# A change to a kernel

A Trainium2 kernel in Tile for eight cores. Each change is traced through the code before it is run; then its result is given, and at the end why.

## The inputs

From the reference program:

~~~python
D_MODEL = 1024
BATCH = 1
SEQ = 1024
DEPTH = 1
DN_HEAD_DIM = 128
DN_WIDTH = D_MODEL // 2
DN_HEADS = DN_WIDTH // DN_HEAD_DIM
SHORT_CONV = 4
GLA_VAL_DIM = 128
GLA_WIDTH = D_MODEL - DN_WIDTH
GLA_HEADS = GLA_WIDTH // GLA_VAL_DIM
GLA_KEY_DIM = GLA_VAL_DIM // 2
GLA_GATE_RANK = 16
GLA_TAU = 16.0
MIX_WIDTH = DN_WIDTH + GLA_WIDTH
IN_SPLITS = (DN_WIDTH, DN_WIDTH, DN_WIDTH, DN_WIDTH, DN_HEADS, DN_HEADS,
             GLA_HEADS * GLA_KEY_DIM, GLA_HEADS * GLA_KEY_DIM, GLA_WIDTH, GLA_WIDTH, GLA_GATE_RANK)
IN_WIDTH = sum(IN_SPLITS)
CHUNK = 64
D_FF = 2816
FFN_CONV = 3
ALPHA = (2.0 * DEPTH) ** 0.25
BETA_INIT = (8.0 * DEPTH) ** -0.25
EPS = 1e-6
kernel_name = "hybrid_deltanet_gla_convffn_deepnorm_adaln"
_first_inputs = setup_float32
_narrow_inputs = setup_float32
~~~

The reference program's inputs, by name, type and shape, before any split over the cores:

~~~text
x: bfloat16 [1, 1024, 1024]
c: bfloat16 [1, 1024]
ln0_g: bfloat16 [1024]
ln0_b: bfloat16 [1024]
w_ada: bfloat16 [1, 1024, 6144]
b_ada: bfloat16 [1, 6144]
w_in: bfloat16 [1, 1024, 3608]
dn_conv: bfloat16 [1, 4, 1536]
dn_a_log: bfloat16 [1, 4]
dn_dt_bias: bfloat16 [1, 4]
dn_norm_g: bfloat16 [1, 128]
gla_w_gate2: bfloat16 [1, 16, 256]
gla_b_gate: bfloat16 [1, 256]
gla_norm_g: bfloat16 [1, 128]
w_o: bfloat16 [1, 1024, 1024]
ln1_g: bfloat16 [1, 1024]
ln1_b: bfloat16 [1, 1024]
ffn_w_up: bfloat16 [1, 1024, 5632]
ffn_conv: bfloat16 [1, 3, 5632]
ffn_conv_b: bfloat16 [1, 5632]
ffn_w_down: bfloat16 [1, 2816, 1024]
ln2_g: bfloat16 [1, 1024]
ln2_b: bfloat16 [1, 1024]
~~~

## The kernel

This version passes the check below. Parts that the changes do not touch are left out, as marked.

~~~python
import numpy as np
import ml_dtypes
import concourse.bass as bass
from concourse import mybir
BF = mybir.dt.bfloat16
F32 = mybir.dt.float32
AF = mybir.ActivationFunctionType
ALU = mybir.AluOpType
AX = mybir.AxisListType
GROUPS = [list(range(8))]
ALPHA = 2.0 ** 0.25
EPS = 1e-6
NFF = 22
def input_shard_spec():
    r8 = ("core_a", "core_b", "hbm")
    hd = ("core_b", "hbm")
    return {
        "c": (None, r8),
        "w_ada": (None, r8, None),
        "dn_a_log": (None, hd),
        "gla_w_gate2": (None, None, hd),
        "gla_b_gate": (None, hd),
    }
LIMIT = 206 * 1024
LIFE = {
    "cf": (0, 1), "id0": (0, 9), "dum": (0, 0), "acs": (0, 0), "cb": (0, 7), "wupA": (0, 6), "wupB": (1, 6), "wdn": (5, 7), "wo": (0, 5),
    "r0T": (0, 5), "zg": (3, 4), "g2b": (0, 9), "b2b": (0, 9), "gtb": (0, 9),
    "wada": (0, 1), "xs": (0, 0), "xh": (0, 0), "xn": (0, 0), "xnh": (0, 0), "xr": (0, 4), "hT": (0, 2),
    "v1": (0, 0), "v2": (0, 0), "v3": (0, 4), "wqkv": (0, 1), "wgqk": (0, 2), "wzvg": (0, 2), "wgt": (0, 0),
    "ng": (0, 3), "diag": (0, 2), "gT": (0, 2), "ya": (0, 0), "sp": (0, 1), "laU": (0, 1), "dec": (0, 1),
    "dinc": (0, 3), "dstr": (0, 2), "E1": (0, 1), "E2": (0, 2), "E3": (0, 3), "E4": (0, 2), "pre": (0, 2),
    "KT": (1, 3), "QT": (1, 3), "K": (1, 3), "Q": (1, 3), "V": (1, 3), "vg": (0, 4), "sz": (0, 1),
    "qdm": (0, 3), "qd": (0, 4), "qg": (0, 4), "kdm": (0, 3), "gkT": (0, 3), "gkd": (0, 3), "gat": (0, 4),
    "Sx": (1, 4), "gS": (1, 3), "gSb": (1, 4), "sq": (1, 2), "sqT": (1, 2), "szv": (0, 3), "ez": (3, 3), "orow": (3, 4), "dfT": (3, 4), "gSin": (2, 4), "rxg": (2, 4), "kd": (1, 3), "vk": (1, 3), "deG": (1, 3),
    "N": (2, 2), "att": (2, 4), "SP": (3, 4), "rx": (3, 4), "Sin": (4, 4), "junk": (4, 4), "oz": (4, 4),
    "send": (4, 4), "recv": (4, 4), "oT": (4, 5), "dgt": (0, 0),
    "vv": (5, 5), "ony": (5, 5), "mean": (5, 5), "msq": (5, 5), "var": (5, 5), "rstd": (5, 5), "xc": (5, 5), "xt": (5, 6),
    "h1": (5, 6), "x1T": (5, 7), "act": (6, 7), "x1": (7, 7), "y2": (7, 7), "fin": (7, 8), "allo": (8, 8),
    "X4": (2, 3), "u": (3, 4), "nw": (3, 3), "AT": (3, 3), "QeT": (3, 4), "QPT": (3, 4),
}
def _consts():
    i = np.arange(128)
    r, c = i[:, None], i[None, :]
    up = (r <= c).astype(np.float32)
    gt = (r > c).astype(np.float32)
    one = np.ones((128, 128), np.float32)
    mid = np.broadcast_to((r <= 63), (128, 128)).astype(np.float32)
    f32 = np.concatenate(
        [up, gt, one, -(up - mid) / 16.0, -up / 16.0, -gt / 16.0], axis=1
    ).astype(np.float32)
    ident = np.eye(128, dtype=np.float32)
    def bd(k):
        return ((r // k) == (c // k)).astype(np.float32)
    masks = [ident, up, (r < c).astype(np.float32), bd(8)]
    for k in (8, 16, 32, 64):
        masks.append(-(bd(2 * k) - bd(k)) * up)
    b16 = np.concatenate(masks, axis=1).astype(ml_dtypes.bfloat16)
    fl = np.zeros((8, 128, 2), np.float32)
    for p in range(8):
        fl[p, :, 0] = 1.0 if p >= 4 else 0.0
        fl[p, :, 1] = 1.0 if p > 0 else 0.0
    return f32, b16, fl
def kernel(tc, ins, outs):
    nc = tc.nc
    f32np, b16np, flnp = _consts()
    f32_d = nc.inline_tensor(f32np, name="cf32")
    b16_d = nc.inline_tensor(b16np, name="cb16")
    id_d = nc.inline_tensor(np.eye(128, dtype=np.float32).astype(ml_dtypes.bfloat16), name="cid")
    fl_d = nc.inline_tensor(flnp, name="cflag")
    pid = nc.partition_id()
    s = pid // 4
    h = pid % 4
    x = ins["x"][0]
    w_in = ins["w_in"][0].rearrange("(k p) n -> p k n", p=128)
    with tc.sbuf_pool(name="pers", bufs=1) as P, tc.psum_pool(name="ps", bufs=4) as PP:
        placed = []
        def ps(dt=F32, tag="mm"):
            return PP.tile([128, 2048 // (4 if dt == F32 else 2)], dt, name=tag, tag=tag)
        def pf(dt=F32):
            return ps(dt, "fl")
        def sb(name, shape, dt=BF, life=None):
            b, d = life or LIFE.get(name, (0, 9))
            n = 1
            for v_ in shape[1:]:
                n *= v_
            n = -(-n * (4 if dt == F32 else 2) // 32) * 32
            off = 0
            for o_, sz_, b_, d_ in sorted(placed):
                if b <= d_ and b_ <= d and off + n > o_ and o_ + sz_ > off:
                    off = o_ + sz_
            assert off + n <= LIMIT, (name, off, n, sorted(placed))
            placed.append((off, n, b, d))
            return P.tile(shape, dt, name=name, offset=off)
        cf = sb("cf", [128, 768], F32)
        cb = sb("cb", [128, 8, 128])
        ident = sb("id0", [128, 128])[:]
        flag = sb("flag", [128, 2], F32)
        U, LG, ONE = cf[:, 0:128], cf[:, 128:256], cf[:, 256:384]
        UMU = cf[:, 384:640]
        LG16 = cf[:, 640:768]
        m_inc, m_str, m_bd8 = cb[:, 1, :], cb[:, 2, :], cb[:, 3, :]
        halfm = sb("halfm", [128, 8], F32)
        halfp = sb("halfp", [128, 4], F32)
        epst = sb("epst", [128, 1], F32)
        wupA = sb("wupA", [128, 4, 5632])
        wupB = sb("wupB", [128, 4, 5632])
        wdn = sb("wdn", [128, NFF, 1024])
        wo = sb("wo", [128, 8, 1024])
        r0T = sb("r0T", [128, 8, 130])
        zg = sb("zg", [128, 4, 2, 128])
        cv1 = sb("cv1", [128, 124], F32)
        cv2 = sb("cv2", [128, 100], F32)
        cv3 = sb("cv3", [128, 44], F32)
        modA = sb("modA", [128, 16], F32)
        modB = sb("modB", [128, 32], F32)
        def after(inst, others):
            inst = getattr(inst, "ins", inst)
            for o_ in others:
                tc.add_manual_dep(inst, getattr(o_, "ins", o_).name, mybir.DependencyInfo(mybir.DependencyClass.NoSync, mybir.DependencyReason.DATA), reason="table order")
        def table(name, others):
            after(nc.scalar.preload_act_table_set(name), others)
        exps, silus = [], []
        table("natural_log_exp_and_others", [])
        wada = sb("wada", [128, 6144])
        ccol = sb("ccol", [128, 1])
        xs = sb("xs", [128, 4, 1024])
        xh = sb("xh", [5, 1024])
        v1 = sb("v1", [64, 128])
        v1b = sb("v1b", [60, 128], life=(0, 0))
        v2 = sb("v2", [100, 128])
        v3 = sb("v3", [44, 128])
        wqkv = sb("wqkv", [128, 3, 8, 128])
        wgqk = sb("wgqk", [128, 2, 8, 64])
        wzvg = sb("wzvg", [128, 8, 384])
        wgt = sb("wgt", [128, 8, 24])
        wg2 = sb("wg2", [16, 64])
        gb = sb("gb", [1, 64])
        dtb = sb("dtb", [1, 4])
        alog = sb("alog", [128, 1])
        ng = sb("ng", [128, 2, 128])
        q1, q2 = nc.sync, nc.scalar
        def rows(name):
            return ins[name].rearrange("o (j p) -> (o j) p", p=128) if len(ins[name].shape) == 2 else ins[name].rearrange("(j p) -> j p", p=128)
        nc.gpsimd.memset(halfm[:], -0.5)
        nc.gpsimd.memset(halfp[:], 0.5)
        nc.gpsimd.memset(epst[:], EPS)
        dum = sb("dum", [128, 512])
        nc.vector.memset(dum[:], 0.0)
        nc.gpsimd.dma_start(out=v1[0:48, :], in_=rows("b_ada"))
        nc.gpsimd.dma_start(out=v1[48:56, :], in_=rows("ln0_g"))
        nc.gpsimd.dma_start(out=v1[56:64, :], in_=rows("ln0_b"))
        nc.gpsimd.dma_start(out=wg2[:], in_=ins["gla_w_gate2"][0])
        nc.gpsimd.dma_start(out=gb[:], in_=ins["gla_b_gate"][:, :])
        nc.gpsimd.dma_start(out=dtb[:], in_=ins["dn_dt_bias"][:, :])
        q2.dma_start(out=ccol[:], in_=ins["c"].rearrange("o p -> p o"))
        q1.dma_start(out=xh[0:3, :], in_=x[509:512, :])
        q1.dma_start(out=xh[3:5, :], in_=x[bass.ds((pid * 128 + 1022) % 1024, 2), :])
        for c in range(2):
            q1.dma_start(out=xs[:, c, :], in_=x[bass.ds(s * 512 + c * 128, 128), :])
        q1.dma_start(out=wada[:, 0:2048], in_=ins["w_ada"][0][:, 0:2048])
        for c in range(2, 4):
            q1.dma_start(out=xs[:, c, :], in_=x[bass.ds(s * 512 + c * 128, 128), :])
        q2.dma_start(out=ident, in_=id_d[:, :])
        def warm(n, src=None):
            pt = pf()
            for _ in range(n):
                nc.tensor.matmul(pt[:], dum[:, 0:128], dum[:] if src is None else src, start=True, stop=True)
        warm(8)
        b_adaT = cv1[:, 0:48]
        g0, b0 = cv1[:, 48:56], cv1[:, 56:64]
        g1, b1 = cv1[:, 64:72], cv1[:, 72:80]
        fcb = cv1[:, 80:124]
        gT = sb("gT", [25, 512], F32)
        rhs2 = sb("rhs2", [25, 72], F32)
        nc.gpsimd.memset(gT[:], 1.0)
        brow = sb("brow", [1, 72], F32)
        nc.gpsimd.memset(rhs2[:], 0.0)
        nc.gpsimd.memset(brow[:], 0.0)
        nc.gpsimd.tensor_scalar(rhs2[0:16, 0:64], wg2[:], -1.0, None, op0=ALU.mult)
        nc.gpsimd.tensor_copy(rhs2[0:24, 64:68], ident[0:24, 16:20])
        nc.gpsimd.tensor_scalar(rhs2[0:24, 68:72], ident[0:24, 20:24], -1.0, None, op0=ALU.mult)
        nc.gpsimd.tensor_scalar(brow[:, 0:64], gb[:], -1.0, None, op0=ALU.mult)
        nc.gpsimd.tensor_copy(brow[:, 64:68], dtb[:])
        nc.sync.dma_start(out=rhs2[24:25, :], in_=brow[:])
        with tc.manual_schedule(engines={mybir.EngineType.PE, mybir.EngineType.DVE, mybir.EngineType.Activation}):
            ce = sb("ce", [128, 4], F32)
            cond = sb("cond", [128, 1])
            nc.scalar.activation(ce[:, 0:1], ccol[:], AF.Exp, scale=-1.0)
            nc.vector.tensor_scalar(ce[:, 1:2], ce[:, 0:1], 1.0, None, op0=ALU.add)
            nc.vector.reciprocal(ce[:, 2:3], ce[:, 1:2])
            nc.vector.tensor_tensor(cond[:], ccol[:], ce[:, 2:3], op=ALU.mult)
            xn = sb("xn", [128, 4, 1024])
            xnh = sb("xnh", [5, 1024])
            st = sb("st", [128, 3, 2, 6], F32)
            mv = sb("mv", [128, 4, 2], F32)
            hst = sb("hst", [5, 6], F32)
            acs = sb("acs", [128, 1024])
            rs = sb("rs", [128, 4], F32)
            lnv = sb("lnv", [128, 4], F32)
            def act_stats(src, n, mean, ssq, sm):
                nc.scalar.activation(acs[0:n, :], src, AF.Identity, accum_out=sm)
                nc.scalar.activation(mean, sm, AF.Copy, scale=-1.0 / 1024)
                nc.scalar.activation(acs[0:n, :], src, AF.Square, bias=mean, accum_out=ssq)
            act_stats(xh[:], 5, hst[:, 0:1], hst[:, 1:2], hst[:, 2:3])
            nc.scalar.activation(hst[:, 3:4], hst[:, 1:2], AF.Ln, scale=1.0 / 1024, bias=epst[0:5])
            nc.scalar.activation(hst[:, 4:5], hst[:, 3:4], AF.Exp, scale=-0.5)
            nc.gpsimd.tensor_scalar(xnh[:], xh[:], hst[:, 0:1], hst[:, 4:5], op0=ALU.add, op1=ALU.mult)
            def ada(j0, j1, name, gate, gate2=None):
                n = j1 - j0
                pt = ps()
                for j in range(j0, j1):
                    nc.tensor.matmul(pt[:, j - j0:j - j0 + 1], wada[:, j * 128:(j + 1) * 128], cond[:], start=True, stop=True)
                mine = sb("mine" + name, [128, n], F32, life=(0, 5))
                every = sb("every" + name, [128, 8, n], F32, life=(0, 5))
                nc.vector.tensor_copy(mine[:], pt[:, 0:n])
                if gate2 is not None:
                    nc.vector.tensor_copy(gate2, mine[:, 0:1])
                with tc.collective(replica_groups=GROUPS, shared_outs=[every[:]], sems=1) as cc:
                    cc.remote_dma_broadcast_einops(every[:], mine[:], remote_sem=cc.sems[0], repeat="R p f -> S p R f")
                    if gate is not None:
                        nc.gpsimd.tensor_copy(gate, mine[:, 0:1])
                    cc.wait_inc(cc.sems[0], 16, acquire=[every[:]])
                return every
            for c in range(2):
                for i in range(2):
                    nc.vector.bn_stats(st[:, c, i, :], xs[:, c, i * 512:(i + 1) * 512])
                nc.vector.bn_aggr(mv[:, c, :], st[:, c, :, :])
            nc.scalar.activation(lnv[:, 0:2], mv[:, 0:2, 1:2].rearrange("p a o -> p (a o)"), AF.Ln, bias=epst[:])
            nc.scalar.activation(rs[:, 0:2], lnv[:, 0:2], AF.Exp, scale=-0.5)
            warm(4, xs[:, 0, 0:512])
            warm(4, xs[:, 1, 0:512])
            evA = ada(0, 16, "A", None, wqkv[:, 1, 0, 0:1])
            nc.gpsimd.dma_start(out=v1b[0:8, :], in_=rows("ln1_g"))
            nc.gpsimd.dma_start(out=v1b[8:16, :], in_=rows("ln1_b"))
            nc.gpsimd.dma_start(out=v1b[16:60, :], in_=rows("ffn_conv_b"))
            for t in range(4):
                nc.gpsimd.dma_start(
                    out=v2[88 + 3 * t:91 + 3 * t, :],
                    in_=ins["dn_conv"][0, t, :].rearrange("(q h p) -> h q p", q=3, p=128)[bass.ds(h, 1), :, :].rearrange("o q p -> (o q) p"),
                )
            nc.gpsimd.dma_start(out=v2[0:88, :], in_=ins["ffn_conv"][0, 0:2, :].rearrange("t (j p) -> (t j) p", p=128))
            pcv = pf(BF)
            nc.tensor.transpose(pcv[:, 0:64], v1[0:64, :], ident[0:64, 0:64])
            nc.vector.tensor_copy(cv1[:, 0:64], pcv[:, 0:64])
            warm(2, xs[:, 2, 0:512])
            warm(2, xs[:, 3, 0:512])
            q1.dma_start(out=wgt[:, :, 0:16], in_=w_in[:, :, 3592:3608])
            q1.dma_start(out=wgt[:, :, 16:24], in_=w_in[:, :, 2048:2056])
            for i in range(2):
                q1.dma_start(out=wqkv[:, 1, 4 * i:4 * i + 4], in_=w_in[:, 4 * i:4 * i + 4, bass.ds(h * 128 + 512, 128)])
            q1.dma_start(out=cf[:], in_=f32_d[:, :])
            q1.dma_start(out=alog[:], in_=ins["dn_a_log"][:, :].to_broadcast((128, 1)))
            q1.dma_start(out=flag[:], in_=fl_d[bass.ds(pid, 1), :, :].rearrange("o p f -> (o p) f"))
            q1.dma_start(out=wqkv[:, 0], in_=w_in[:, :, bass.ds(h * 128, 128)])
            q1.dma_start(out=wqkv[:, 2], in_=w_in[:, :, bass.ds(h * 128 + 1024, 128)])
            for i, off in enumerate((1536, 3080, 2568)):
                q1.dma_start(out=wzvg[:, :, i * 128:(i + 1) * 128], in_=w_in[:, :, bass.ds(h * 128 + off, 128)])
            q1.dma_start(out=cb[:], in_=b16_d.rearrange("p (a b) -> p a b", b=128))
            for i in range(2):
                q1.dma_start(out=wgqk[:, i], in_=w_in[:, :, bass.ds(h * 64 + 2056 + 256 * i, 64)])
            q1.dma_start(out=wada[:, 2048:6144], in_=ins["w_ada"][0][:, 2048:6144])
            q1.dma_start(out=v3[:], in_=ins["ffn_conv"][0, 2, :].rearrange("(j p) -> j p", p=128))
            q1.dma_start(out=ng[:, 0, :], in_=ins["dn_norm_g"][:, :].to_broadcast((128, 128)))
            q1.dma_start(out=ng[:, 1, :], in_=ins["gla_norm_g"][:, :].to_broadcast((128, 128)))
            for i in range(2):
                nc.vector.bn_stats(st[:, 2, i, :], xs[:, 2, i * 512:(i + 1) * 512])
            nc.vector.bn_aggr(mv[:, 2, :], st[:, 2, :, :])
            for c in range(2):
                nc.vector.tensor_scalar(xn[:, c, :], xs[:, c, :], mv[:, c, 0:1], rs[:, c:c + 1], op0=ALU.subtract, op1=ALU.mult)
            act_stats(xs[:, 3, :], 128, mv[:, 3, 0:1], mv[:, 3, 1:2], lnv[:, 3:4])
            nc.scalar.activation(lnv[:, 2:3], mv[:, 2, 1:2], AF.Ln, bias=epst[:])
            nc.scalar.activation(rs[:, 2:3], lnv[:, 2:3], AF.Exp, scale=-0.5)
            nc.vector.tensor_scalar(xn[:, 2, :], xs[:, 2, :], mv[:, 2, 0:1], rs[:, 2:3], op0=ALU.subtract, op1=ALU.mult)
            nc.scalar.activation(lnv[:, 3:4], mv[:, 3, 1:2], AF.Ln, scale=1.0 / 1024, bias=epst[:])
            nc.scalar.activation(rs[:, 3:4], lnv[:, 3:4], AF.Exp, scale=-0.5)
            ptk = [ps(BF) for _ in range(4)]
            pwm = pf()
            def trn(c):
                for k in range(8):
                    nc.tensor.transpose(ptk[k // 2][:, (k % 2) * 512 + c * 128:(k % 2) * 512 + (c + 1) * 128], xn[:, c, k * 128:(k + 1) * 128], ident)
            trn(0)
            trn(1)
            pcv2 = pf(BF)
            nc.tensor.transpose(pcv2[:, 0:60], v1b[:], ident[0:60, 0:60])
            nc.tensor.transpose(pcv2[:, 128:228], v2[:], ident[0:100, 0:100])
            trn(2)
            pth = pf(BF)
            pth3 = pth[:, 0:64].rearrange("p (k f) -> p k f", f=8)
            for k in range(8):
                nc.tensor.transpose(pth3[:, k, 0:5], xnh[:, k * 128:(k + 1) * 128], ident[0:5, 0:5])
            for _ in range(2):
                nc.tensor.matmul(pwm[:], dum[:, 0:128], xn[:, 2, 0:512], start=True, stop=True)
            nc.vector.tensor_copy(cv2[:], pcv2[:, 128:228])
            nc.vector.tensor_copy(cv1[:, 64:124], pcv2[:, 0:60])
            nc.vector.tensor_scalar(xn[:, 3, :], xs[:, 3, :], mv[:, 3, 0:1], rs[:, 3:4], op0=ALU.add, op1=ALU.mult)
            trn(3)
            sumA = sb("sumA", [128, 16], F32)
            nc.vector.tensor_reduce(sumA[:], evA[:].rearrange("p r j -> p j r"), axis=AX.X, op=ALU.add)
            nc.vector.tensor_tensor(modA[:], sumA[:], b_adaT[:, 0:16], op=ALU.add)
            S1 = sb("S1", [128, 8], F32)
            B1 = sb("B1", [128, 8], F32)
            t8 = sb("t8", [128, 8], F32)
            nc.vector.tensor_scalar(t8[:], modA[:, 8:16], 1.0, None, op0=ALU.add)
            nc.vector.tensor_tensor(S1[:], g0, t8[:], op=ALU.mult)
            nc.vector.tensor_tensor(t8[:], b0, t8[:], op=ALU.mult)
            nc.vector.tensor_tensor(B1[:], t8[:], modA[:, 0:8], op=ALU.add)
            hT = sb("hT", [128, 8, 512])
            hTh = sb("hTh", [128, 8, 4])
            def bc8(ap, n):
                return ap.unsqueeze(2).to_broadcast((128, 8, n))
            for k in range(8):
                if k in (0, 3, 6):
                    nc.scalar.activation(hT[:, k, :], ptk[k // 2][:, (k % 2) * 512:(k % 2) * 512 + 512], AF.Identity, bias=B1[:, k:k + 1], scale=S1[:, k:k + 1])
                else:
                    nc.vector.tensor_scalar(hT[:, k, :], ptk[k // 2][:, (k % 2) * 512:(k % 2) * 512 + 512], S1[:, k:k + 1], B1[:, k:k + 1], op0=ALU.mult, op1=ALU.add)
            xhT = sb("xhT", [128, 8, 5], F32)
            nc.vector.tensor_copy(xhT[:], pth3[:, :, 0:5])
            th = sb("th", [128, 8, 3], F32)
            nc.vector.tensor_tensor(th[:], xhT[:, :, 0:3], bc8(S1[:], 3), op=ALU.mult)
            nc.vector.tensor_tensor(hTh[:, :, 0:3], th[:], bc8(B1[:], 3), op=ALU.add)
        def f4(t):
            return t.rearrange("p c f -> p (c f)")
        def bc4(m, n=128):
            return m.unsqueeze(1).to_broadcast((m.shape[0], 4, n))
        diag = sb("diag", [128, 12, 128])
        for i in (1, 0, 2):
            for j in range(4):
                nc.gpsimd.tensor_scalar(diag[:, 3 * j + i, :], ident, cv2[:, 88 + 3 * j + i:89 + 3 * j + i], None, op0=ALU.mult)
        xr = sb("xr", [128, 1024])
        nc.gpsimd.tensor_copy(xr[:], xn[:, bass.ds(h, 1), :].rearrange("p o f -> p (o f)"))
        pre = sb("pre", [128, 3, 516])
        def proj(i):
            pt = pf()
            for k in range(8):
                nc.tensor.matmul(pt[:], wqkv[:, i, k, :], hT[:, k, :], start=k == 0, stop=k == 7)
            if i:
                nc.vector.tensor_copy(pre[:, i, 4:516], pt[:])
            else:
                nc.scalar.copy(pre[:, i, 4:516], pt[:])
        vg = sb("vg", [128, 4, 128])
        zraw = sb("szv", [128, 4, 256])
        ez = sb("ez", [128, 4, 256], F32)
        def zvg(c):
            pt = pf()
            for k in range(8):
                nc.tensor.matmul(pt[:, 0:384], hT[:, k, c * 128:(c + 1) * 128], wzvg[:, k, :], start=k == 0, stop=k == 7)
            nc.vector.tensor_copy(vg[:, c, :], pt[:, 256:384])
            nc.vector.tensor_copy(zraw[:, c, :], pt[:, 0:256])
        KT = sb("KT", [128, 512])
        QT = sb("QT", [128, 512])
        K = sb("K", [128, 4, 128])
        Q = sb("Q", [128, 4, 128])
        V = sb("V", [128, 4, 128])
        def convT(i, dT):
            pt = pf()
            for j in range(4):
                nc.tensor.matmul(pt[:], diag[:, 3 * j + i, :], pre[:, i, 1 + j:513 + j], start=j == 0, stop=j == 3)
            silus.append(nc.scalar.activation(dT[:], pt[:], AF.Silu))
        def convR(i, dR):
            pt = pf()
            for c in range(4):
                for j in range(4):
                    nc.tensor.matmul(pt[:, c * 128:(c + 1) * 128], pre[:, i, 1 + j + 128 * c:129 + j + 128 * c], diag[:, 3 * j + i, :], start=j == 0, stop=j == 3)
            silus.append(nc.scalar.activation(f4(dR[:]), pt[:], AF.Silu))
        ssn = sb("ssn", [128, 2, 4], F32)
        rn = sb("rn", [128, 2, 4], F32)
        ri = sb("ri", [128, 4], F32)
        cs = sb("cs", [128, 4], F32)
        onb = sb("onb", [128, 1])
        nc.gpsimd.memset(onb[:], 1.0)
        sqT = sb("sqT", [128, 2, 512])
        with tc.manual_schedule(engines={mybir.EngineType.PE}):
            pg = ps()
            for k in range(8):
                nc.tensor.matmul(pg[0:24, :], wgt[:, k, :], hT[:, k, :], start=k == 0, stop=k == 7)
            nc.scalar.copy(gT[0:24, :], pg[0:24, :])
            proj(1)
            pyd = ps()
            pyd4 = pyd[:, 0:32].rearrange("p (c f) -> p c f", f=8)
            for c in range(4):
                nc.tensor.matmul(pyd4[:, c, :], gT[:, c * 128:(c + 1) * 128], rhs2[:, 64:72], start=True, stop=True)
            yd = sb("yd", [128, 32], F32)
            spd = sb("spd", [128, 4, 8], F32)
            nea = sb("nea", [128, 1], F32)
            exps.append(nc.scalar.activation(nea[:], alog[:], AF.Exp))
            nc.scalar.activation(yd[:], pyd[:, 0:32], AF.Abs)
            nc.scalar.activation(yd[:], yd[:], AF.Exp, scale=-1.0)
            nc.scalar.activation(yd[:], yd[:], AF.Ln, bias=1.0)
            nc.vector.scalar_tensor_tensor(f4(spd[:]), pyd[:, 0:32], 0.0, yd[:], op0=ALU.max, op1=ALU.add)
            la = sb("la", [128, 4], F32)
            lb = sb("lb", [128, 4], F32)
            beta = sb("beta", [128, 4], F32)
            nc.vector.tensor_scalar(la[:], spd[:, :, bass.ds(h, 1)].rearrange("p c o -> p (c o)"), nea[:], -1.0, op0=ALU.mult, op1=ALU.mult)
            laU = sb("laU", [128, 4, 128], F32)
            for c in range(0, 4, 2):
                nc.vector.tensor_tensor(laU[:, c:c + 2], U.unsqueeze(1).to_broadcast((128, 2, 128)), la[:, c:c + 2].unsqueeze(2).to_broadcast((128, 2, 128)), op=ALU.mult)
            nc.vector.tensor_copy(lb[:], spd[:, :, bass.ds(h + 4, 1)].rearrange("p c o -> p (c o)"))
            phh = pf()
            for i in range(3):
                for k in range(8):
                    nc.tensor.matmul(phh[:, i * 8:i * 8 + 3], wqkv[:, i, k, :], hTh[:, k, 0:3], start=k == 0, stop=k == 7)
            nc.vector.tensor_scalar(pre[:, :, 1:4], phh[:, 0:24].rearrange("p (i f) -> p i f", f=8)[:, :, 0:3], flag[:, 0:1], None, op0=ALU.mult)
            proj(0)
            eG = sb("eG", [128, 12], F32)
            pd = ps()
            for c in range(4):
                nc.tensor.matmul(pd[:, c * 128:(c + 1) * 128], LG, laU[:, c, :], start=True, stop=True)
            pe = ps()
            nc.tensor.matmul(pe[:, 0:4], U, la[:], start=True, stop=True)
            nc.tensor.matmul(pe[:, 4:8], LG, la[:], start=True, stop=True)
            nc.tensor.matmul(pe[:, 8:12], ONE, la[:], start=True, stop=True)
            dec = sb("dec", [128, 4, 128])
            dinc = sb("dinc", [128, 4, 128])
            dstr = sb("dstr", [128, 4, 128])
            exps.append(nc.scalar.activation(f4(dec[:]), pd[:], AF.Exp))
            exps.append(nc.scalar.activation(beta[:], lb[:], AF.Exp, scale=-1.0))
            exps.append(nc.scalar.activation(eG[:], pe[:, 0:12], AF.Exp))
            nc.vector.tensor_tensor(dstr[:], dec[:], bc4(m_str), op=ALU.mult)
            table("silu_and_others", exps)
            proj(2)
            convT(1, KT)
            convT(0, QT)
# ... lines 423 to 434 left out
            N = sb("N", [128, 4, 128])
# ... lines 436 to 444 left out
        evB = ada(16, 48, "B", wo[:, 0, 0:1])
        wup_d = ins["ffn_w_up"][0].rearrange("(k p) n -> p k n", p=128)
        wdn_d = ins["ffn_w_down"][0].rearrange("(k p) n -> p k n", p=128)
        q1.dma_start(out=wo[:], in_=ins["w_o"][0].rearrange("(k p) n -> p k n", p=128))
        for k in range(4):
            q1.dma_start(out=wupA[:, k, :], in_=wup_d[:, k, :])
# ... lines 451 to 453 left out
        nc.vector.tensor_scalar(ssn[:, 1, :], pss[:, 4:8], EPS, None, op0=ALU.add)
        py = pf()
        py4 = py[:, 0:256].rearrange("p (c f) -> p c f", f=64)
        for c in range(4):
            nc.tensor.matmul(py4[:, c, :], gT[:, c * 128:(c + 1) * 128], rhs2[:, 0:64], start=True, stop=True)
        ya = sb("ya", [128, 256], F32, life=(0, 2))
        sp = sb("sp", [128, 4, 64], F32, life=(0, 2))
        nc.scalar.activation(ya[:], py[:, 0:256], AF.Abs)
        nc.scalar.activation(ya[:], ya[:], AF.Exp, scale=-1.0)
        nc.scalar.activation(ya[:], ya[:], AF.Ln, bias=1.0)
        nc.vector.scalar_tensor_tensor(f4(sp[:]), py[:, 0:256], 0.0, ya[:], op0=ALU.max, op1=ALU.add)
        E13 = sb("E1", [64, 4, 2, 128], F32, life=(0, 3))
        E2 = sb("E2", [64, 4, 128], F32)
        E4 = sb("E4", [128, 4, 64], F32)
        E1, E3 = E13[:, :, 0, :], E13[:, :, 1, :]
        pb = [pf(), pf()]
        for c in range(4):
            nc.tensor.matmul(pb[c // 2][0:64, (c % 2) * 256:(c % 2) * 256 + 256], sp[:, c, 0:64], UMU, start=True, stop=True)
        pl = pf()
        for c in range(4):
            nc.tensor.matmul(pl[:, c * 64:(c + 1) * 64], LG16, sp[:, c, 0:64], start=True, stop=True)
# ... lines 475 to 479 left out
        def nt(name):
            return sb(name, [128, 4, 128], life=LIFE.get(name, (2, 2)))
        ib = bc4(ident)
        ib2 = ident.unsqueeze(1).to_broadcast((128, 2, 128))
        T = {n: nt(n) for n in ("Nd", "NdT", "INdT", "N2", "A2", "N2T", "A4", "WT", "X0", "XT0", "Z0", "X1", "XT1", "Z1", "X2", "XT2", "Z2", "X3", "XT3", "Z3", "X4")}
        Nl = [nt("Nl%d" % i) for i in range(4)]
# ... lines 486 to 500 left out
        def mm(g, lhs, rhs, eye=False):
            pt = ps()
            for i in range(2):
                c = 2 * g + i
                o_ = pt[:, i * 128:(i + 1) * 128]
                if eye:
                    nc.tensor.matmul(o_, ident, ident, start=True, stop=False)
                nc.tensor.matmul(o_, lhs[:, c, :], rhs[:, c, :], start=not eye, stop=True)
            return pt[:, 0:256].rearrange("p (c f) -> p c f", f=128)
        def inv(g):
            sl = slice(2 * g, 2 * g + 2)
            A, D = nc.scalar.copy, nc.vector.tensor_copy
            E, F = (A, D) if g == 0 else (D, A)
            nc.vector.tensor_tensor(T["Nd"][:, sl], N[:, sl], m_bd8.unsqueeze(1).to_broadcast((128, 2, 128)), op=ALU.mult)
            yield
            pt = ps(BF)
            for i in range(2):
                nc.tensor.transpose(pt[:, i * 128:(i + 1) * 128], T["Nd"][:, 2 * g + i, :], ident)
            v = pt[:, 0:256].rearrange("p (c f) -> p c f", f=128)
            A(T["NdT"][:, sl], v)
# ... lines 521 to 560 left out
        def filler():
            pq = pf()
            for k in range(8):
                nc.tensor.matmul(pq[0:64, :], wgqk[:, 0, k, :], hT[:, k, :], start=k == 0, stop=k == 7)
# ... lines 565 to 567 left out
            nc.vector.scalar_tensor_tensor(qd[:], pq[0:64, :].rearrange("p (c f) -> p c f", f=128), 0.125, E3, op0=ALU.mult, op1=ALU.mult)
            pk = pf()
            for k in range(8):
                nc.tensor.matmul(pk[0:64, :], wgqk[:, 1, k, :], hT[:, k, :], start=k == 0, stop=k == 7)
# ... lines 572 to 575 left out
            for c in range(2, 4):
                zvg(c)
            pt = pf(BF)
            for cc_ in range(4):
                nc.tensor.transpose(pt[:, cc_ * 64:(cc_ + 1) * 64], gkT[:, cc_ * 128:(cc_ + 1) * 128], ident[0:64, 0:64])
            nc.vector.tensor_tensor(f4(gkd[:]), pt[:, 0:256], f4(E4[:]), op=ALU.mult)
            yield
        def run(gens):
            while gens:
                for g in list(gens):
                    try:
                        next(g)
                    except StopIteration:
                        gens.remove(g)
# ... lines 590 to 606 left out
        X = T["X4"]
        pga = pf()
        p4 = pga[:].rearrange("p (c f) -> p c f", f=128)
        for c in range(4):
            nc.tensor.matmul(p4[0:64, c, :], kdm[:, c, 0:64], qdm[:, c, :], start=True, stop=True)
            nc.tensor.matmul(p4[64:128, c, 64:128], kdm[:, c, 64:128], qdm[:, c, 64:128], start=True, stop=True)
        pgs = pf()
        for c in range(4):
            nc.tensor.matmul(pgs[0:64, c * 128:(c + 1) * 128], gkd[:, c, :], vg[:, c, :], start=True, stop=True)
        u = nt("u")
        nw = nt("nw")
        AT = nt("AT")
        QeT = nt("QeT")
        pu = []
        for c in range(4):
# ... lines 622 to 624 left out
            nc.vector.tensor_scalar(u[:, c, :], pt[:, 0:128], br[:, c:c + 1], None, op0=ALU.mult)
            nc.gpsimd.tensor_scalar(deG[:, c, :], ident, eG[:, c:c + 1], None, op0=ALU.mult)
        nc.scalar.copy(gS[:, 0, :], pgs[0:64, 0:128])
        nc.scalar.copy(gSb[:, 0, :], pgs[0:64, 0:128])
        for c in range(4):
            pt = ps()
            nc.tensor.matmul(pt[:, 0:128], nw[:, c, :], kd[:, c, :], start=True, stop=True)
            nc.vector.scalar_tensor_tensor(AT[:, c, :], ident, eG[:, 8 + c:9 + c], pt[:, 0:128], op0=ALU.mult, op1=ALU.add)
        for c in range(4):
            nc.scalar.activation(ez[:, c, :], zraw[:, c, :], AF.Exp, scale=-1.0)
            nc.gpsimd.tensor_tensor(zraw[:, c, :], zraw[:, c, :], ng[:].rearrange("p a f -> p (a f)"), op=ALU.mult)
        for c in range(1, 4):
# ... lines 637 to 639 left out
            else:
                nc.scalar.copy(Sx[0:64, 128:256], gS[:, c, :])
        pkq = pf()
        for c in range(4):
            cc_ = slice(c * 128, (c + 1) * 128)
            nc.tensor.matmul(pkq[:, cc_], KT[:, cc_], QT[:, cc_], start=True, stop=True)
        SP = sb("SP", [128, 3, 256])
        for c in range(4):
            pt = ps()
            nc.tensor.matmul(pt[:, 0:128], kd[:, c, :], u[:, c, :], start=True, stop=c == 0)
            if c == 0:
                nc.tensor.matmul(pt[:, 128:256], AT[:, 0, :], ident, start=True, stop=True)
            elif c < 3:
                nc.tensor.matmul(pt[:, 0:128], AT[:, c, :], SP[:, c - 1, 0:128], start=False, stop=True)
# ... lines 654 to 680 left out
        QPT = nt("QPT")
        for c in range(1, 4):
            pt = pf()
            nc.tensor.matmul(pt[:, 0:128], SP[:, c - 1, 128:256], QeT[:, c, :], start=True, stop=True)
            nc.scalar.copy(QPT[:, c, :], pt[:, 0:128])
# ... lines 686 to 692 left out
        dfT = sb("dfT", [128, 4, 2, 128])
        po = [pf() for _ in range(4)]
        for c in range(4):
            d, g = po[c][:, 0:128], po[c][:, 128:256]
# ... lines 697 to 702 left out
        Sin = sb("Sin", [128, 256])
        nc.vector.tensor_copy(Sin[:], rx[:, bass.ds(pid, 1), :].rearrange("p o f -> p (o f)"))
        for c in range(4):
            d, g = po[c][:, 0:128], po[c][:, 128:256]
# ... lines 707 to 714 left out
        for c in range(4):
            nc.vector.tensor_scalar(dfT[:, c, 0, :], ident, ft[:, c, 0:1], None, op0=ALU.mult)
            nc.scalar.activation(dfT[:, c, 1, :], ident, AF.Identity, scale=ft[:, c, 1:2])
        send = sb("send", [128, 8, 2, 130])
        recv = sb("recv", [128, 8, 2, 130])
        for j in range(2):
# ... lines 721 to 724 left out
            A, D = (nc.scalar.copy, nc.vector.tensor_copy) if j else (nc.vector.tensor_copy, nc.scalar.copy)
            A(send[:, 0:4, j, 2:130], src)
            D(send[:, 4:8, j, 2:130], src)
        for o_ in (0, 4):
            E = nc.vector.tensor_copy if o_ else nc.scalar.copy
            E(send[:, o_ + 1:o_ + 4, :, 0:2], send[:, o_:o_ + 3, :, 128:130])
            E(send[:, o_, :, 0:2], send[:, o_ + 3, :, 128:130])
        with tc.collective(replica_groups=GROUPS, shared_outs=[recv[:]], sems=1) as cc:
            cc.remote_dma_broadcast_einops(recv[:].rearrange("p a b f -> p a (b f)"), send[:].rearrange("p a b f -> p a (b f)"), remote_sem=cc.sems[0], rearrange="R p S f -> S p R f")
            cc.wait_inc(cc.sems[0], 16, acquire=[recv[:]])
        pcv = pf(BF)
        nc.tensor.transpose(pcv[:, 0:44], v3[:], ident[0:44, 0:44])
        nc.vector.tensor_copy(cv3[:], pcv[:, 0:44])
        sumB = sb("sumB", [128, 32], F32)
        nc.vector.tensor_reduce(sumB[:], evB[:].rearrange("p r j -> p j r"), axis=AX.X, op=ALU.add)
# ... lines 740 to 754 left out
        nc.vector.tensor_scalar(b0a[:], b0, ALPHA, None, op0=ALU.mult)
        pt = pf(BF)
        for k in range(8):
            nc.tensor.transpose(pt[:, k * 128:(k + 1) * 128], xr[:, k * 128:(k + 1) * 128], ident)
        for k in range(8):
            if k % 2:
# ... lines 761 to 767 left out
        for j in range(2):
            E = nc.vector.tensor_copy if j else nc.scalar.copy
            E(oT[:, j, :, 2:130], recv[:, bass.ds(s * 4, 4), j, 2:130])
        nc.vector.tensor_copy(oT[:, :, :, 0:2], recv[:, bass.ds((pid + 7) % 8 // 4 * 4, 4), :, 0:2].rearrange("p h j f -> p j h f"))
        for k in range(0, NFF, 2):
            q1.dma_start(out=wdn[:, k:k + 2, :], in_=wdn_d[:, k:k + 2, :])
# ... lines 774 to 812 left out
        def wk(nm):
            if nm not in ring:
                ring[nm] = [[sb("%s%d" % (nm, i_), [128, 128], life=(6, 6)) for i_ in range(4)], 0]
            lst = ring[nm]
            lst[1] += 1
            return lst[0][lst[1] % 4]
        act = sb("act", [128, NFF, 128])
        def conv(o_, j, dst):
            t0 = wk("t0")
            t1 = wk("t1")
            nc.scalar.activation(t0[:], o_[:, 2:130], AF.Identity, scale=cv3[:, j:j + 1], bias=fcb[:, j:j + 1])
            nc.vector.scalar_tensor_tensor(t1[:], o_[:, 1:129], cv2[:, 44 + j:45 + j], t0[:], op0=ALU.mult, op1=ALU.add)
            nc.vector.scalar_tensor_tensor(dst, o_[:, 0:128], cv2[:, j:j + 1], t1[:], op0=ALU.mult, op1=ALU.add)
        for i in range(NFF):
            pts = []
            for a, j in enumerate((i, NFF + i)):
                pt = pf() if a else ps()
                pts.append(pt)
                for k in range(8):
# ... lines 832 to 839 left out
        x1 = sb("x1", [128, 1024])
        pt = ps(BF)
        for k in range(8):
            nc.tensor.transpose(pt[:, k * 128:(k + 1) * 128], x1T[:, k, :], ident)
        nc.scalar.copy(x1[:], pt[:])
        one32 = sb("one32", [128, 128], F32, life=(7, 7))
        nc.gpsimd.memset(one32[:], 1.0)
        gtb = sb("gtb", [128, 1024], F32, life=(7, 7))
        dgt = sb("dgt", [128, 8, 128], F32, life=(7, 7))
        for k in range(8):
            nc.vector.tensor_scalar(dgt[:, k, :], ident, gtf1[:, k:k + 1], None, op0=ALU.mult)
        g2b = sb("g2b", [128, 1024], life=(7, 9))
        b2b = sb("b2b", [128, 1024], life=(7, 9))
        q1.dma_start(out=g2b[:], in_=ins["ln2_g"][:, :].to_broadcast((128, 1024)))
        q1.dma_start(out=b2b[:], in_=ins["ln2_b"][:, :].to_broadcast((128, 1024)))
        y2 = sb("y2", [128, 1024], F32)
        yn = sb("yn", [128, 1024], life=(7, 7))
        st2 = sb("st2", [128, 4, 6], F32)
        mv2 = sb("mv2", [128, 2], F32)
# ... lines 859 to 893 left out
        for i in range(2):
            sl = slice(i * 512, (i + 1) * 512)
            (nc.sync if i else nc.scalar).dma_start(out=o3[:, :, sl], in_=allo[:, i])
~~~

## The check

Each version is built for the chip and then run in the instruction-level simulator with its race detector on. The run must end, and the outputs must be finite and agree with the reference within bounds. A version can fail by a data race, a semaphore race, a deadlock, NaN or inf, wrong values, a read of memory that it has not written, or a refusal by the build. The simulator fills memory that was never written with NaN and refuses most reads of bytes that still belong to an earlier tile. Tile gives a tile its slot at its first write; tiles of one tag take their slots in the order in which the code first writes them, while other ready work may be reordered; a deadlock over slots is found when the kernel is built.

## Change 1, to the kernel above

~~~diff
--- before.py
+++ after.py
@@ -126,8 +126,8 @@
         xs = sb("xs", [128, 4, 1024])
         xh = sb("xh", [5, 1024])
         v1 = sb("v1", [64, 128])
-        v1b = sb("v1b", [60, 128], life=(0, 0))
-        v2 = sb("v2", [100, 128])
+        v1b = sb("v1b", [108, 128], life=(0, 0))
+        v2 = sb("v2", [88, 128])
         v3 = sb("v3", [44, 128])
         wqkv = sb("wqkv", [128, 3, 8, 128])
         wgqk = sb("wgqk", [128, 2, 8, 64])
@@ -149,9 +149,14 @@
         nc.gpsimd.dma_start(out=v1[0:48, :], in_=rows("b_ada"))
         nc.gpsimd.dma_start(out=v1[48:56, :], in_=rows("ln0_g"))
         nc.gpsimd.dma_start(out=v1[56:64, :], in_=rows("ln0_b"))
-        nc.gpsimd.dma_start(out=wg2[:], in_=ins["gla_w_gate2"][0])
-        nc.gpsimd.dma_start(out=gb[:], in_=ins["gla_b_gate"][:, :])
-        nc.gpsimd.dma_start(out=dtb[:], in_=ins["dn_dt_bias"][:, :])
+        nc.gpsimd.dma_start(out=v1b[0:8, :], in_=rows("ln1_g"))
+        nc.gpsimd.dma_start(out=v1b[8:16, :], in_=rows("ln1_b"))
+        nc.gpsimd.dma_start(out=v1b[16:60, :], in_=rows("ffn_conv_b"))
+        nc.gpsimd.dma_start(out=v1b[60:108, :], in_=ins["dn_conv"][0].rearrange("t (j p) -> (t j) p", p=128))
+        nc.gpsimd.dma_start(out=v2[0:88, :], in_=ins["ffn_conv"][0, 0:2, :].rearrange("t (j p) -> (t j) p", p=128))
+        pcv = pf(BF)
+        nc.tensor.transpose(pcv[:, 0:64], v1[0:64, :], ident[0:64, 0:64])
+        nc.vector.tensor_copy(cv1[:, 0:64], pcv[:, 0:64])
         q2.dma_start(out=ccol[:], in_=ins["c"].rearrange("o p -> p o"))
         q1.dma_start(out=xh[0:3, :], in_=x[509:512, :])
         q1.dma_start(out=xh[3:5, :], in_=x[bass.ds((pid * 128 + 1022) % 1024, 2), :])
@@ -160,6 +165,9 @@
         q1.dma_start(out=wada[:, 0:2048], in_=ins["w_ada"][0][:, 0:2048])
         for c in range(2, 4):
             q1.dma_start(out=xs[:, c, :], in_=x[bass.ds(s * 512 + c * 128, 128), :])
+        q2.dma_start(out=wg2[:], in_=ins["gla_w_gate2"][0])
+        q2.dma_start(out=gb[:], in_=ins["gla_b_gate"][:, :])
+        q2.dma_start(out=dtb[:], in_=ins["dn_dt_bias"][:, :])
         q2.dma_start(out=ident, in_=id_d[:, :])
         def warm(n, src=None):
             pt = pf()
@@ -170,18 +178,6 @@
         g0, b0 = cv1[:, 48:56], cv1[:, 56:64]
         g1, b1 = cv1[:, 64:72], cv1[:, 72:80]
         fcb = cv1[:, 80:124]
-        gT = sb("gT", [25, 512], F32)
-        rhs2 = sb("rhs2", [25, 72], F32)
-        nc.gpsimd.memset(gT[:], 1.0)
-        brow = sb("brow", [1, 72], F32)
-        nc.gpsimd.memset(rhs2[:], 0.0)
-        nc.gpsimd.memset(brow[:], 0.0)
-        nc.gpsimd.tensor_scalar(rhs2[0:16, 0:64], wg2[:], -1.0, None, op0=ALU.mult)
-        nc.gpsimd.tensor_copy(rhs2[0:24, 64:68], ident[0:24, 16:20])
-        nc.gpsimd.tensor_scalar(rhs2[0:24, 68:72], ident[0:24, 20:24], -1.0, None, op0=ALU.mult)
-        nc.gpsimd.tensor_scalar(brow[:, 0:64], gb[:], -1.0, None, op0=ALU.mult)
-        nc.gpsimd.tensor_copy(brow[:, 64:68], dtb[:])
-        nc.sync.dma_start(out=rhs2[24:25, :], in_=brow[:])
         with tc.manual_schedule(engines={mybir.EngineType.PE, mybir.EngineType.DVE, mybir.EngineType.Activation}):
             ce = sb("ce", [128, 4], F32)
             cond = sb("cond", [128, 1])
@@ -230,18 +226,6 @@
             warm(4, xs[:, 0, 0:512])
             warm(4, xs[:, 1, 0:512])
             evA = ada(0, 16, "A", None, wqkv[:, 1, 0, 0:1])
-            nc.gpsimd.dma_start(out=v1b[0:8, :], in_=rows("ln1_g"))
-            nc.gpsimd.dma_start(out=v1b[8:16, :], in_=rows("ln1_b"))
-            nc.gpsimd.dma_start(out=v1b[16:60, :], in_=rows("ffn_conv_b"))
-            for t in range(4):
-                nc.gpsimd.dma_start(
-                    out=v2[88 + 3 * t:91 + 3 * t, :],
-                    in_=ins["dn_conv"][0, t, :].rearrange("(q h p) -> h q p", q=3, p=128)[bass.ds(h, 1), :, :].rearrange("o q p -> (o q) p"),
-                )
-            nc.gpsimd.dma_start(out=v2[0:88, :], in_=ins["ffn_conv"][0, 0:2, :].rearrange("t (j p) -> (t j) p", p=128))
-            pcv = pf(BF)
-            nc.tensor.transpose(pcv[:, 0:64], v1[0:64, :], ident[0:64, 0:64])
-            nc.vector.tensor_copy(cv1[:, 0:64], pcv[:, 0:64])
             warm(2, xs[:, 2, 0:512])
             warm(2, xs[:, 3, 0:512])
             q1.dma_start(out=wgt[:, :, 0:16], in_=w_in[:, :, 3592:3608])
@@ -281,8 +265,8 @@
             trn(0)
             trn(1)
             pcv2 = pf(BF)
-            nc.tensor.transpose(pcv2[:, 0:60], v1b[:], ident[0:60, 0:60])
-            nc.tensor.transpose(pcv2[:, 128:228], v2[:], ident[0:100, 0:100])
+            nc.tensor.transpose(pcv2[:, 0:108], v1b[:], ident[0:108, 0:108])
+            nc.tensor.transpose(pcv2[:, 128:216], v2[:], ident[0:88, 0:88])
             trn(2)
             pth = pf(BF)
             pth3 = pth[:, 0:64].rearrange("p (k f) -> p k f", f=8)
@@ -290,7 +274,8 @@
                 nc.tensor.transpose(pth3[:, k, 0:5], xnh[:, k * 128:(k + 1) * 128], ident[0:5, 0:5])
             for _ in range(2):
                 nc.tensor.matmul(pwm[:], dum[:, 0:128], xn[:, 2, 0:512], start=True, stop=True)
-            nc.vector.tensor_copy(cv2[:], pcv2[:, 128:228])
+            nc.vector.tensor_copy(cv2[:, 0:88], pcv2[:, 128:216])
+            nc.vector.tensor_copy(cv2[:, 88:100], pcv2[:, 60:108].rearrange("p (a h) -> p a h", h=4)[:, :, bass.ds(h, 1)].rearrange("p a o -> p (a o)"))
             nc.vector.tensor_copy(cv1[:, 64:124], pcv2[:, 0:60])
             nc.vector.tensor_scalar(xn[:, 3, :], xs[:, 3, :], mv[:, 3, 0:1], rs[:, 3:4], op0=ALU.add, op1=ALU.mult)
             trn(3)
@@ -322,6 +307,18 @@
             return t.rearrange("p c f -> p (c f)")
         def bc4(m, n=128):
             return m.unsqueeze(1).to_broadcast((m.shape[0], 4, n))
+        gT = sb("gT", [25, 512], F32)
+        rhs2 = sb("rhs2", [25, 72], F32)
+        nc.gpsimd.memset(gT[:], 1.0)
+        brow = sb("brow", [1, 72], F32)
+        nc.gpsimd.memset(rhs2[:], 0.0)
+        nc.gpsimd.memset(brow[:], 0.0)
+        nc.gpsimd.tensor_scalar(rhs2[0:16, 0:64], wg2[:], -1.0, None, op0=ALU.mult)
+        nc.gpsimd.tensor_copy(rhs2[0:24, 64:68], ident[0:24, 16:20])
+        nc.gpsimd.tensor_scalar(rhs2[0:24, 68:72], ident[0:24, 20:24], -1.0, None, op0=ALU.mult)
+        nc.gpsimd.tensor_scalar(brow[:, 0:64], gb[:], -1.0, None, op0=ALU.mult)
+        nc.gpsimd.tensor_copy(brow[:, 64:68], dtb[:])
+        nc.sync.dma_start(out=rhs2[24:25, :], in_=brow[:])
         diag = sb("diag", [128, 12, 128])
         for i in (1, 0, 2):
             for j in range(4):
~~~

### Trace

1. Hunks in order.
   - `v1b` grows from 60 to 108 partitions, and `v2` shrinks from 100 to 88.
   - The gpsimd loads of `wg2`, `gb`, `dtb` are replaced by loads of `v1b` (four pieces, the last all of `dn_conv`) and `v2`. The `pcv` transpose (PSUM tag "fl") and its copy to `cv1[:, 0:64]` now stand here.
   - `wg2`, `gb`, `dtb` load on `q2`, before the `ident` load.
   - The `gT`/`rhs2`/`brow` block leaves this place.
   - The old `v1b`, `v2`, `pcv` lines after `ada(0, 16, "A", ...)` go.
   - The `pcv2` transposes become 108 and 88 columns wide.
   - `cv2` is filled by two copies, the second with a dynamic head index.
   - The `gT`/`rhs2`/`brow` block returns after the `bc4` definition.

2. `v1b` shapes and rows. Pieces 0:8, 8:16, 16:60 and 60:108 cover all 108 rows. `ln1_g` and `ln1_b` give 1024/128 = 8 rows each, and `ffn_conv_b` gives 5632/128 = 44, so 16+44 = 60. `dn_conv` has 4 taps of 3*512 = 1536 columns, so 12 rows per tap and 48 in all. The tile's bytes per partition stay 128*2 = 256, as do `v2`'s, so no placement changes size. Rows of `v2`: 2*44 = 88, all written. Every row that the new transposes read has a writer above.

3. `pcv2` columns. Is there an overlap? The first transpose writes columns 0:108 and the second 128:216 of a [128, 1024] bf16 tile, 432 bytes at most, within one 2 KiB bank. The unit-step counts 108 and 88 are even and start on 4-byte boundaries, which is the condition under which the Trainium skill's PSUM page says that each 2-byte transposed element lands at its own address. A transpose of 2-byte elements never accumulates, so the second clearing the bank's bits loses nothing of the first. The identity slices [0:108, 0:108] and [0:88, 0:88] fit the operands' partition counts.

4. The head selection. Row of `dn_conv` in `v1b`: 60 + 12t + j, where j = 4q + h. The view `"p (a h) -> p a h", h=4` over 48 columns has a = 3t + q.
   - First, t=0, q=0, h=0: column 60 goes to `cv2` 88.
   - Middle, t=2, q=1, h=3: a = 7, column 60+28+3 = 91, to `cv2` 95.
   - Last, t=3, q=2, h=3: a = 11, column 107, to `cv2` 99.
   The old rows were 88 + 3t + q, the same places, and `diag` reads `88 + 3 * j + i` accordingly. The source is PSUM read by VectorE as bf16 at a step of 8 bytes, and the output is SBUF, which is legal for that engine. `cv1[:, 64:124]` still takes columns 0:60. The values agree.

5. The moved `gT` block. Do its readers still follow it? `gT` is first used by `nc.scalar.copy(gT[0:24, :], pg[0:24, :])` and then the `pyd` matmuls, both in the later manual block, after the new position. `rhs2[24:25, :]` comes by `nc.sync.dma_start` from `brow`, also before the `pyd` matmuls in the text, so a tracked dependency exists. `wg2`, `gb`, `dtb` are written by `q2` loads that now precede the gpsimd readers. The lines that feed `ident` to this block are also earlier. The names and their widths are unchanged. The cost is only that the `rhs2` row queues on sync behind the bulk loads.

6. The moved `pcv`. Its reads are `v1[0:64, :]` and `ident[0:64, 0:64]`. The `v1` rows come from the three gpsimd loads written just above: 48+8+8 = 64. `ident` is `sb("id0", [128, 128])[:]`, allocated but not filled by that call. Who writes it before this line?

7. The list of writers before the transpose: memsets of `halfm`, `halfp`, `epst`, `dum`, then loads of `v1`, `v1b`, `v2`. None targets `id0`. The only writer printed is `q2.dma_start(out=ident, in_=id_d[:, :])`, and after the change it stands below the transpose, after `ccol`, `xh`, `xs`, `wada`, `wg2`, `gb` and `dtb`. In the passing version `pcv` stood inside the manual block, far below the `ident` load, so the read had its writer in front.

8. Could the scheduler still put the load first? Dependencies are taken from the order of accesses in the code. The transpose is recorded as a read of `id0` with no earlier write, so no wait on the load is made for it. The load, seen second, is a write after a read and has to wait for the transpose. The ordering is therefore the wrong way round, and no slack in the queues restores it. Tile also gives a tile its slot at its first write, and `id0` has had none when it is read.

9. Do the bytes perhaps hold something valid? `id0` has life (0, 9) and is placed third, after `cf` (3072 bytes) and `cb` (2048 bytes, whose life 0–7 overlaps). Nothing else placed over stages 0 to 9 shares those bytes. They are unwritten, which the simulator fills with NaN. What hangs on this transpose is `cv1[:, 0:64]`: `b_ada`, `g0` and `b0`, which feed `modA`, `S1`, `B1` and all of `hT`.

10. Remaining places. The `warm(8)` matmuls use only `dum`, written by VectorE earlier. `pcv` now takes an "fl" slot before `warm(8)`; its one reader, the copy, follows at once, so its slot can be released, and no slot cycle appears among four buffers. `cv1[:, 0:64]` is read later, by `modA`, `S1` and the rest. The `LIFE` values of `gT` (0, 2) still reach its uses; its allocation is later in the placement order, with no total that can be formed from the printed lines.

11. Weighing. The head indexing, the rearranged rows and the moved bias block hold. The single fault is the transpose that reads `ident` ahead of the only line that writes it, and it occurs on every schedule, since the recorded order makes the load follow the read. It should be met first as a read of memory never written, near the very start. A refusal at build time is a lesser possibility.

Verdict before the run: it reads memory that it has not written, or goes out of bounds (chance of passing: 3 in 100).

### Result

The version read memory that it had not written, or went out of bounds.

~~~text
concourse.bass_interp.WorkerFailure: Worker process crashed during simulation: 1 (exit code 1), 2 (exit code 1), 3 (exit code 1), 4 (exit code 1), 5 (exit code 1), 6 (exit code 1), 7 (exit code 1), 8 (exit code 1)
Worker 1 raised RuntimeError: Attempt to read data for sbuf tensor id0_109 (id: 8) accessed memory that's uninitialized
(The other workers' errors are in this exception's `raised`, and on stderr.)
~~~

## Why change 1 failed

Another version passed the same check. Against the failing version:

~~~diff
--- before.py
+++ after.py
@@ -154,9 +154,6 @@
         nc.gpsimd.dma_start(out=v1b[16:60, :], in_=rows("ffn_conv_b"))
         nc.gpsimd.dma_start(out=v1b[60:108, :], in_=ins["dn_conv"][0].rearrange("t (j p) -> (t j) p", p=128))
         nc.gpsimd.dma_start(out=v2[0:88, :], in_=ins["ffn_conv"][0, 0:2, :].rearrange("t (j p) -> (t j) p", p=128))
-        pcv = pf(BF)
-        nc.tensor.transpose(pcv[:, 0:64], v1[0:64, :], ident[0:64, 0:64])
-        nc.vector.tensor_copy(cv1[:, 0:64], pcv[:, 0:64])
         q2.dma_start(out=ccol[:], in_=ins["c"].rearrange("o p -> p o"))
         q1.dma_start(out=xh[0:3, :], in_=x[509:512, :])
         q1.dma_start(out=xh[3:5, :], in_=x[bass.ds((pid * 128 + 1022) % 1024, 2), :])
@@ -226,6 +223,9 @@
             warm(4, xs[:, 0, 0:512])
             warm(4, xs[:, 1, 0:512])
             evA = ada(0, 16, "A", None, wqkv[:, 1, 0, 0:1])
+            pcv = pf(BF)
+            nc.tensor.transpose(pcv[:, 0:64], v1[0:64, :], ident[0:64, 0:64])
+            nc.vector.tensor_copy(cv1[:, 0:64], pcv[:, 0:64])
             warm(2, xs[:, 2, 0:512])
             warm(2, xs[:, 3, 0:512])
             q1.dma_start(out=wgt[:, :, 0:16], in_=w_in[:, :, 3592:3608])
~~~

The message names the tile: an instruction read `id0_109` while it was uninitialized. `ident` is `sb("id0", [128, 128])[:]`, a view that allocates without filling. Change 1 moved `nc.tensor.transpose(pcv[:, 0:64], v1[0:64, :], ident[0:64, 0:64])` up behind the `v2` load. The only printed line that fills it, `q2.dma_start(out=ident, in_=id_d[:, :])`, stands below.

Tile builds dependencies from the history of accesses in code order. The transpose therefore had no earlier write to wait for, and the load, coming second, became a write that must follow the read. Queue timing cannot rescue that order. The message does not name the instruction; this transpose is the only `ident` reader above the load, where no line is left out, and the only one among the lines that the passing version moves.

In the passing kernel `pcv` stood after `ada(0, 16, "A", ...)`, below the load. Hunk 1 removes the early transpose and hunk 2 puts it back there, so the read waits for the load. That is a cure. The other parts of the change stay in the passing version.

A chip would be harmed too (not run): by the Trainium skill a PE transpose multiplies by the identity operand, so stale SBUF bytes there would spoil `cv1[:, 0:64]`, hence `modA`, `S1` and `B1`.

The trace in hindsight. The forecast was right. Steps 6 to 8 decided it: `ident` allocated but unfilled, its one writer below the transpose, and the dependency recorded the wrong way round. Recounting gives the same figures: 60 + 48 = 108 rows of `v1b`, 2*44 = 88 of `v2`, column 60 + 4*7 + 3 = 91 going to `cv2` 95, and 3072 and 2048 bytes ahead of `id0`. Step 10 left the space after moving `gT` without a total; the passing version keeps that move, along with the head selection, the wider `pcv2` transposes and the `q2` loads, so the simulator raised nothing against them.

To carry over. When an instruction is moved up, list each operand it reads, constants such as an identity tile included, and find the line that fills it above the new position, because Tile orders accesses by their place in the code.
